# A change to a kernel

A Trainium2 kernel in raw Bass. Each change is traced through the code before it is run; then its result is given, and at the end why.

## The inputs

From the reference program:

~~~python
D_MODEL = 1024
BATCH = 1
SEQ = 256
DEPTH = 1
N_MIXERS = 2
ATT_HEADS = 8
ATT_HEAD_DIM = D_MODEL // ATT_HEADS
MOBA_BLOCK = 256
MOBA_TOPK = 3
MOBA_QUERY_CHUNK = 32
MLSTM_HEADS = 8
MLSTM_DV = D_MODEL // MLSTM_HEADS
MLSTM_DQK = MLSTM_DV // 2
MLSTM_CHUNK = 64
GATE_SOFTCAP = 15.0
D_FF = 4 * D_MODEL
RMS_EPS = 1e-6
N_ATTN_LAYERS = (DEPTH + N_MIXERS - 1) // N_MIXERS
N_MLSTM_LAYERS = DEPTH // N_MIXERS
DEPTH_2 = 2
CHUNK = 64
Q_BLOCK = 128
HEAD_DIM = 64
CONV_WIDTH = D_MODEL // 2
LRU_WIDTH = D_MODEL // 2
CONV_GROUPS = CONV_WIDTH // HEAD_DIM
LRU_HEADS = LRU_WIDTH // HEAD_DIM
SHORT_CONV_K = 3
LRU_CONV_K = 4
RG_C = 8.0
SB_HEADS = D_MODEL // HEAD_DIM
D_FF_2 = ((8 * D_MODEL // 3 + 255) // 256) * 256
N_MOD = 6
EPS = 1e-6
_drawn_inputs = setup_inputs
def setup_inputs(seed=0):
    out = dict(first_inputs(seed))
    for name, value in second_inputs(seed + 1).items():
        if name != "x":
            out[name + "_2"] = value
    return out
def setup_inputs(seed=0):
    import zlib
    import numpy as np
    out = dict(_drawn_inputs(seed))
    spreads = {}
    factors = {'l0_ada_b_2': 2.716,
     'l0_mix_norm_2': 8.0,
     'l0_conv_b_b_2': 64.0,
     'l0_rg_a_w_2': 3.487,
     'l0_rg_a_b_2': 64.0,
     'l0_rg_x_b_2': 64.0,
     'l0_ffn_norm_2': 64.0,
     'l1_ada_b_2': 4.141,
     'l1_mix_norm_2': 64.0,
     'l1_q_norm_2': 64.0,
     'l1_k_norm_2': 64.0,
     'l1_ffn_norm_2': 64.0,
     'l1_w_qkv_2': 2.669,
     'l1_w_out_2': 2.672}
    for name, (base, spread) in spreads.items():
        noise = np.random.default_rng([zlib.crc32(name.encode()), seed]).standard_normal(out[name].shape)
        drawn = base * np.exp(spread * noise) if base else spread * noise
        out[name] = __import__('jax').numpy.asarray(drawn.astype(out[name].dtype))
    for name, factor in factors.items():
        out[name] = (out[name] * factor).astype(out[name].dtype)
    return out
~~~

## The kernel

This version passes the check below. Parts that the changes do not touch are left out, as marked.

~~~python
from contextlib import ExitStack
import concourse.bass as bass
from concourse import mybir
F32 = mybir.dt.float32
F32R = mybir.dt.float32r
ALU = mybir.AluOpType
ACT = mybir.ActivationFunctionType
AX = mybir.AxisListType
P = 128
TOK = 256
NT = TOK // P
D = 1024
KB = D // P
CH = 512
HALF = 256
UNIT = 2048
PART = UNIT // 2
SLOTS = 4
EPS = 1e-6
NEG = -1e30
HEADS = 8
DH = D // HEADS
SB_HEADS = 16
SB_DH = D // SB_HEADS
# ... lines 25 to 30 left out
NJ_MLP = F_MLP // CH
NJ_SG = F_SG // 256
SC = P + TOK
U_QKV1 = 0
U_WO1 = U_QKV1 + 12
U_MLP = U_WO1 + 4
U_WIN = U_MLP + 4 * NJ_MLP
# ... lines 38 to 42 left out
U_END = U_SG1 + 3 * NJ_SG
# ... lines 44 to 63 stand in the diff
OUT_HI_FIRST = ((0, 1), (1, 1), (0, 0), (1, 0))
def plus(base, i, per):
    return base if i is None else i * per + base
def block_program(nc, a, out):
    ctx = ExitStack()
    with ctx:
        def sb(name, shape, dt=F32):
            return ctx.enter_context(nc.sbuf_tensor(name, shape, dt))
        def ps(name, shape):
            return ctx.enter_context(nc.psum_tensor(name, shape, F32))
        def sem(name):
            return ctx.enter_context(nc.semaphore(name))
# ... lines 76 to 78 left out
        ada_raw = sb("ada_raw", [P, 3, UNIT])
        mod = sb("mod", [P, 6 * D])
        gate_ffn = sb("gate_ffn", [P, D])
        x = sb("x", [P, NT, D])
        xn = sb("xn", [P, NT, D])
        aT = sb("aT", [P, 2, KB, TOK], F32R)
        aT_hi, aT_lo = aT[:, 0, :, :], aT[:, 1, :, :]
        hT_hi = sb("hT_hi", [P, 4, TOK], F32R)
        hT_lo = sb("hT_lo", [P, 4, TOK], F32R)
        gain = sb("gain", [P, 4, D])
        qk_gain = sb("qk_gain", [P, 2])
# ... lines 90 to 96 stand in the diff
        silu_c = sb("silu_c", [P, KB])
        rg_w = sb("rg_w", [P, 2, LB, P])
# ... lines 99 to 110 left out
        tokbuf = scratch[:, 0:2048].rearrange("p (c t n) -> p c t n", c=2, t=NT)
        qkT = scratch[:, 2048:6144].rearrange("p (b n) -> p b n", n=TOK)
# ... lines 113 to 124 stand in the diff
        qk_sq = xn_flat[:, 0:1024].rearrange("p (h d) -> p h d", d=SB_DH)
# ... lines 126 to 128 left out
        xr = lru_buf(ada_raw[:, 2, 1024:2048])
        gate_r = lru_buf(scratch[:, 7168:8192])
        gate_i = lru_buf(scratch[:, 8192:9216])
# ... lines 132 to 134 left out
        hbuf = scratch[:, 0:1024].rearrange("p (b n) -> p b n", n=TOK)
        gbuf = scratch[:, 1024:2048].rearrange("p (b n) -> p b n", n=TOK)
# ... lines 137 to 141 left out
        acc = ps("acc", [P, 4, CH])
        ub = ps("ub", [P, 2, CH])
        tp = ps("tp", [P, 2, CH])
# ... lines 145 to 155 left out
        def out_pairs(n):
            b = slice(2 * n, 2 * n + 2)
            if n < 2:
# ... lines 159 to 165 stand in the diff
            return banks.rearrange("p a (b n) -> p b a n", n=TOK)
# ... lines 167 to 176 left out
        hi_done = sem("hi_done")
# ... lines 178 to 184 stand in the diff
        ada_out = sem("ada_out")
        ada_gain_done = sem("ada_gain_done")
        consts = sem("consts")
        pool_chain = sem("pool_chain")
        dve_chain = sem("dve_chain")
        act_chain = sem("act_chain")
        cols_T = sem("cols_T")
        cols_done = sem("cols_done")
# ... lines 193 to 195 left out
        sq_done = sem("sq_done")
        rstd_done = sem("rstd_done")
        xn_done = sem("xn_done")
        nT_done = sem("nT_done")
        n_hi = sem("n_hi")
        n_lo = sem("n_lo")
        x_ready = sem("x_ready")
# ... lines 203 to 219 left out
        o_ready = sem("o_ready")
# ... lines 221 to 233 left out
        act_h = sem("act_h")
        h_ready = sem("h_ready")
# ... lines 236 to 241 left out
        hT_hi_done = sem("hT_hi_done")
        hT_lo_done = sem("hT_lo_done")
        lru_p = sem("lru_p")
        lru_conv = sem("lru_conv")
        lru_xr = sem("lru_xr")
# ... lines 247 to 249 left out
        lru_u = sem("lru_u")
        lru_tap = sem("lru_tap")
        lru_i = sem("lru_i")
        lru_t = sem("lru_t")
        lru_ix = sem("lru_ix")
# ... lines 255 to 264 left out
        qkv1, wo1, up1, down1 = (blocks(a[n][0]) for n in ("attn_w_qkv", "attn_w_o", "w_up", "w_down"))
# ... lines 266 to 268 left out
        ada_w = [blocks(a[f"l{n}_ada_w_2"]) for n in (0, 1)]
        ada_b = [a[f"l{n}_ada_b_2"].rearrange("(a n) -> a n", a=1) for n in (0, 1)]
# ... lines 271 to 273 left out
        C0 = {"qkv1": 0, "win": 4, "qkv2": 5}
        T0 = {"qkv1": 0, "win": 1, "qkv2": 2}
        SG_U = (U_SG0, U_SG1)
        S0 = {0: 0, 1: NJ_SG - 1}
# ... lines 278 to 283 left out
        def _(sp):
# ... lines 285 to 289 left out
            def proj_half(u, w, col, h, i=None, per=0):
                for q in range(2):
                    load_part(2 * u + q, CH, w[:, 4 * h + 2 * q:4 * h + 2 * q + 2, bass.ds(col, CH)], i, per)
            def proj(u, w, col, i=None, per=0):
                for h in range(2):
                    proj_half(u + h, w, col, h, i, per)
            def project_out(u, w, order):
                for n, (c, h) in enumerate(order):
                    proj_half(u + n, w, c * CH, h)
# ... lines 299 to 301 left out
            def proj_T_half(u, w, col, i=None, per=0):
                for q in range(2):
                    load_part(2 * u + q, HALF, w[:, 4 * q:4 * q + 4, bass.ds(col, HALF)], i, per)
            def proj_T(u, w, col, i=None, per=0):
# ... lines 306 to 310 left out
            def load_ada(slot, rb, cols_of, before=None, i=None, per=0):
                if before is not None:
# ... lines 313 to 319 stand in the diff
                sp.dma_start(x[:, t, :], a["x"][0, t * P:(t + 1) * P, :]).then_inc(x_loaded[t], 16)
# ... lines 321 to 340 left out
            sp.wait_ge(consts, 1)
            for g, name in enumerate(("l0_rg_a_w_2", "l0_rg_x_w_2")):
                for e in range(2):
# ... lines 344 to 368 stand in the diff
                    mlp_slice(2 + q, i)
            for h in range(2):
                down(U_WIN - 2 + h, down1, 4 * (NJ_MLP - 1) + 2 * h)
            sp.wait_ge(xn_done, 8)
# ... lines 373 to 382 left out
            def swiglu(layer):
                u = SG_U[layer]
                gate_up(u, layer, 0)
                def one(j, i=None, kb=None):
# ... lines 387 to 397 stand in the diff
                one(NJ_SG - 1)
                down(u + 3 * NJ_SG - 1, sg[layer][2], 2 * (NJ_SG - 1))
# ... lines 400 to 408 left out
            sp.wait_ge(stored, 16 * len(parts))
        @block.gpsimd
        def _(pool):
            n_chain = [0]
            def chained(ins):
# ... lines 414 to 422 stand in the diff
                    n_rstd[0] += 1
# ... lines 424 to 429 left out
            chained(pool.affine_select(out=ident[:, :], in_=ident[:, :], compare_op=ALU.not_equal, fill=1.0,
                                       base=0, pattern=[[-1, P]], channel_multiplier=1))
# ... lines 432 to 438 stand in the diff
                              allow_small_or_imprecise_dtypes=True))
            chained(pool.memset(sb_mask[:, :], 0.0))
            pool.affine_select(out=sb_mask[:, :], in_=sb_mask[:, :], compare_op=ALU.is_ge, fill=NEG, base=-1,
                               pattern=[[-1, P]], channel_multiplier=1).then_inc(consts, 1)
            for lo, n, q0 in ((0, P, 0), (P, TOK, P)):
                part = neg_dist[:, lo:lo + n]
                pool.affine_select(out=part, in_=part, compare_op=ALU.is_ge, fill=NEG, base=q0,
# ... lines 446 to 469 stand in the diff
            for last in (P - 1, SC - 1, SC + P - 1):
# ... lines 471 to 473 left out
        def _(act):
            n_chain = [0]
            def chained(ins):
                n_chain[0] += 1
                ins.then_inc(act_chain, 1)
                act.wait_ge(act_chain, n_chain[0])
# ... lines 480 to 484 left out
            def split_part(v, i=None, per=0):
                act.wait_ge(w_loaded[v % SLOTS], plus(16 * (v // SLOTS + 1), i, 16 * 2 * per // SLOTS))
                if v >= SLOTS:
                    act.wait_ge(w_used, plus(v - SLOTS + 1, i, 2 * per))
                act.activation(w_hi[:, v % SLOTS, :], w_raw[:, v % SLOTS, :], ACT.Copy).then_inc(hi_done, 1)
# ... lines 490 to 495 left out
            def norm(u, layer=None, parts=(0, 0, 0, 0)):
                k = n_norm[0]
                n_norm[0] += 1
                ada_parts(layer, parts[0], parts[1])
                for t in range(NT):
                    if k == 1 and t == 0:
                        continue
                    if k == 0:
                        act.wait_ge(x_loaded[t], 16)
# ... lines 505 to 514 stand in the diff
                    norm_hi(k, 0)
                if k in (0, 2):
                    split_hi(u + 1)
# ... lines 518 to 525 stand in the diff
                    if u is not None and g == 1:
                        split_hi(u)
                    act.wait_ge(nT_done, 4 * k + 2 * t + g + 1)
                    act.activation(aT_hi[:, 4 * g:4 * g + 4, t * P:(t + 1) * P],
                                   norm_banks(k, t)[g].rearrange("p (b n) -> p b n", n=P), ACT.Copy).then_inc(n_hi, 1)
            def post_norm(n, u_end):
                act.wait_ge(tile0_done, n + 1)
                row_square(0, acc_tile(0))
                if n == 0:
                    split_part(2 * u_end + 2)
                    act.wait_ge(x_ready, 1)
                    row_square(0, x[:, 0, :])
                act.wait_ge(w_used, parts_to(u_end))
                if n == 0:
# ... lines 540 to 545 stand in the diff
                for n in range(n0, n1):
                    c = ADA_ORDER[layer][n]
                    if layer and c == 10:
                        act.wait_ge(x_ready, 8)
                    act.wait_ge(ada_sum, 12 * layer + n + 1)
                    dst = mod[:, c * CH:(c + 1) * CH] if c < 10 else gate_ffn[:, (c - 10) * CH:(c - 9) * CH]
                    act.activation(dst, sum_bank(12 * layer + n), ACT.Copy).then_inc(ada_out, 1)
# ... lines 553 to 568 left out
            for step, n in ATT_STEPS:
# ... lines 570 to 593 left out
                elif step == "W":
                    act.wait_ge(pT_ready, n + 1)
                    act.activation(probT[:, n, :], tp[:, n % 2, 0:SC], ACT.Copy).then_inc(pT_copied, 1)
                elif step == "V":
                    act.wait_ge(o_ready, n + 1)
                    act.activation(aT_hi[:, n, :], o_bank[n][:, 0:TOK], ACT.Copy).then_inc(o_hi, 1)
# ... lines 600 to 605 stand in the diff
                split_hi(u + 3)
                act.wait_ge(h_T, 1)
                act.activation(hT_hi[:, :, :].rearrange("p (a b) n -> p a b n", a=2), blocks_in(acc[:, 0:2, :]),
                               ACT.Copy).then_inc(hT_hi_done, 1)
            def mlp_slice(u, j, i=None):
                split_hi(u + 2, i, 8)
                split_hi(u + 3, i, 8)
                act.wait_ge(w_used, parts_to(u + 2, i, 8))
                act.wait_ge(h_ready, plus(j, i, 2))
                act.wait_ge(hT_hi_done, plus(j, i, 2))
                act.activation(gbuf.rearrange("p (b a) n -> p b a n", a=2), blocks_of(ub[:, :, :]),
                               ACT.Relu).then_inc(act_h, 1)
                split_hi(u + 4, i, 8)
                split_hi(u + 5, i, 8)
                act.wait_ge(w_used, parts_to(u + 4, i, 8))
                act.wait_ge(act_h, plus(j + 1, i, 2))
                act.activation(hT_hi[:, :, :], gbuf, ACT.Square).then_inc(hT_hi_done, 1)
            mlp_first(U_MLP)
            mlp_slice(U_MLP + 2, 1)
# ... lines 625 to 643 stand in the diff
                    act.activation(uT[:, b:b + 4, :].rearrange("p (b a) n -> p b a n", a=2), blocks_of(acc[:, 2:4, :]),
# ... lines 645 to 683 left out
# ... lines 684 to 690 stand in the diff
            def swiglu(layer):
                u, j0, g0 = SG_U[layer], H0[layer], S0[layer]
                def hi(j, i=None):
                    act.wait_ge(h_ready, plus(j0 + j + 1, i, 2))
                    act.activation(hT_hi[:, hT_blocks(j), :], sg_h, ACT.Copy).then_inc(hT_hi_done, 1)
# ... lines 696 to 773 left out
        def _(dve):
            n_chain = [0]
            def chained(ins):
                n_chain[0] += 1
                ins.then_inc(dve_chain, 1)
                dve.wait_ge(dve_chain, n_chain[0])
            def split_lo(u, i=None, per=0):
                if u >= U_END:
                    return
                for v in range(2 * u, 2 * u + 2):
                    split_part(v, i, per)
            def split_part(v, i=None, per=0):
                if v == 1:
                    dve.wait_ge(hi0_done, 1)
                else:
                    dve.wait_ge(hi_done, hi_count(v, i, per))
                n = v % SLOTS
                dve.tensor_tensor(w_lo[:, n, :], w_raw[:, n, :], w_hi[:, n, :].bitcast(F32),
                                  ALU.subtract).then_inc(lo_done, 1)
# ... lines 793 to 795 left out
            def bank_lo(dst, hi, bank):
                return dve.tensor_tensor(dst, bank, hi.bitcast(F32), ALU.subtract)
# ... lines 798 to 895 left out
            def gated_norm_halves(n, u_end, g_mod, g, shift, out):
# ... lines 897 to 915 left out
                split_part(2 * u_end + 2)
# ... lines 917 to 929 stand in the diff
                dve.wait_ge(gain_loaded[g], 16)
                part = mod[:, c * D:(c + 1) * D]
                dve.scalar_tensor_tensor(part, part, 1.0, gain[:, g % 4, :], ALU.add, ALU.mult).then_inc(ada_gain_done, 1)
# ... lines 933 to 991 left out
            for step, n in ATT_STEPS:
# ... lines 993 to 1002 left out
                elif step == "T":
# ... lines 1004 to 1053 stand in the diff
            split_lo(U_WIN)
            dve.wait_ge(gain_loaded[3], 16)
            ada_gain(0, 1, 4)
# ... lines 1057 to 1063 stand in the diff
                                            cols[:, b, bias:bias + 1], ALU.mult, ALU.add)
                chained(ins)
            def conv_taps(dst, src, row, width):
                for s in range(1, width):
                    if s > 1:
                        chained(ins)
                    for b in range(LB):
                        w = cols[:, b, row + width - 1 - s:row + width - s]
                        ins = dve.scalar_tensor_tensor(dst[:, b, s:], src[:, b, :TOK - s], w, dst[:, b, s:],
                                                       ALU.mult, ALU.add)
                return ins
            for step, n in LRU_STEPS:
                if step == "L":
                    split_lo(U_WIN + n)
                elif step == "E" and n == 0:
# ... lines 1079 to 1088 stand in the diff
                    conv_last(xr, uT[:, 16:20, :], R_CONV_B, 4, R_CONV_BIAS)
                    conv_taps(xr, uT[:, 16:20, :], R_CONV_B, 4).then_inc(lru_xr, 1)
                elif step == "K":
                    dve.wait_ge(lru_tap, 1)
                    conv_taps(conv_a, uT[:, 4:8, :], R_CONV_A, 3).then_inc(lru_conv, 1)
# ... lines 1094 to 1104 left out
                elif step == "Y":
                    dve.wait_ge(lru_gelu, 1)
                    dve.tensor_tensor(lru_h, lru_h, uT[:, 12:16, :], ALU.mult).then_inc(lru_yb, 1)
                elif step == "R":
                    dve.wait_ge(lru_yb, 1)
# ... lines 1110 to 1119 stand in the diff
            dve.wait_ge(ada_gain_done, 2)
            gated_norm_halves(2, U_SG0, GATE_M, G_F, SH_F, 0)
            def swiglu(layer):
# ... lines 1123 to 1127 left out
                def first():
                    split_lo(u + 2)
                    dve.wait_ge(act_h, j0 + 1)
                    dve.tensor_tensor(sg_h, sg_silu, tp[:, :, TOK:], ALU.mult).then_inc(h_ready, 1)
                    split_lo(u + 3)
                    dve.wait_ge(hT_hi_done, j0 + 1)
# ... lines 1134 to 1141 stand in the diff
                        ada(*adas[0])
                    split_part(2 * v + 4, i, 6)
                    dve.wait_ge(g_rest, plus(g0 + j, i, 2))
                    dve.tensor_tensor(sg_gate, sg_gate, ub[:, :, 0:TOK], ALU.add).then_inc(g_sum, 1)
# ... lines 1146 to 1221 left out
        def _(pe):
# ... lines 1223 to 1318 left out
            def norm_T(k, t):
                for g, bank in enumerate(norm_banks(k, t)):
                    pe.wait_ge(xn_done, 4 * k + 2 * t + g + 1)
                    for b in range(4):
                        last = pe.transpose(bank[:, b * P:(b + 1) * P], xn[:, t, (4 * g + b) * P:(4 * g + b + 1) * P],
                                            ident[:, :])
                    last.then_inc(nT_done, 1)
            def project_T(u, h, banks, i=None, per=0):
                for q in range(2):
                    v = 2 * u + q
                    part_ready(v, i, per)
                    for f in range(2):
                        outp = banks[f][:, h * TOK:(h + 1) * TOK]
                        for k in range(4):
                            c, b = slice(k * HALF + f * P, k * HALF + (f + 1) * P), 4 * q + k
                            wh, wl = w_hi[:, v % SLOTS, c], w_lo[:, v % SLOTS, c]
                            pe.matmul(outp, wh, aT_hi[:, b, :], start=b == 0, stop=False)
                            pe.matmul(outp, wh, aT_lo[:, b, :], start=False, stop=False)
                            last = pe.matmul(outp, wl, aT_hi[:, b, :], start=False, stop=b == KB - 1)
                    last.then_inc(w_used, 1)
# ... lines 1339 to 1380 left out
            def entry(u, banks, gated=False, ada_parts=0):
# ... lines 1382 to 1395 left out
                for t in range(NT):
                    order = ((0, w_hi), (0, w_lo), (1, w_hi), (1, w_lo), (2, w_hi), (3, w_hi)) if gated else (
                        (0, w_hi), (1, w_hi), (0, w_lo), (1, w_lo), (2, w_hi), (3, w_hi))
                    for p, w in order:
# ... lines 1400 to 1403 left out
                            part_ready(2 * u + p)
# ... lines 1405 to 1415 stand in the diff
                            products(1, p, aT_lo, w_hi).then_inc(w_used, 1)
# ... lines 1417 to 1426 left out
            def hidden_T(h, out):
                n = h.shape[-1] // P
                for b in range(n):
                    for t in range(NT):
# ... lines 1431 to 1439 stand in the diff
                        lo_count=lo_count, parts=parts)
            def chunk_T(ct, before):
                if before:
                    pe.wait_ge(cT_a, before)
# ... lines 1444 to 1465 left out
            for step, n in ATT_STEPS:
# ... lines 1467 to 1504 left out
                elif step == "V":
# ... lines 1506 to 1511 left out
                    weighted(o_bank[n][:, 0:TOK], probT[:, n, :], vtok[:, 0, f], vtok[:, 1, f]).then_inc(o_ready, 1)
            ub_banks = ub[:, 0, :], ub[:, 1, :]
            tp_banks = tp[:, 0, :], tp[:, 1, :]
# ... lines 1515 to 1523 stand in the diff
                    project_T(u, 0, ub_banks)
                    pe.wait_ge(h_ready, 1)
                    hidden_T(htok, acc)
                    project_T(u + 1, 1, ub_banks)
                else:
                    hidden(u, i, 8)
                pe.wait_ge(hT_lo_done, plus(j, i, 2))
                down(u + 2, 0, i, 8, first=i is None)
                down(u + 3, 1, i, 8)
                pe.wait_ge(act_h, plus(j + 1, i, 2))
            mlp_slice(1)
# ... lines 1535 to 1557 stand in the diff
                        pe.wait_ge(cT_v, C0["win"] + 1)
                    if c == 3:
# ... lines 1560 to 1569 stand in the diff
                    y = 1 if n < 12 else 2
                    if n % 2 == 0:
# ... lines 1572 to 1577 stand in the diff
                    chunk_T(T0["win"], C0["win"])
                elif step == "G":
                    pe.wait_ge(small_loaded, 16 * 8)
                    pe.wait_ge(lru_xr, 1)
                    if n == 1:
                        pe.wait_ge(lru_r, 1)
                    for b in range(LB):
# ... lines 1585 to 1591 stand in the diff
                entry(u, tp_banks, gated=True)
                pe.wait_ge(ada_out, (16, 24)[layer])
# ... lines 1594 to 1610 left out
                one(NJ_SG - 1)
# ... lines 1612 to 1618 stand in the diff
                for q, k, lo in ((slice(0, P), slice(0, P), 0), (slice(P, TOK), slice(0, TOK), P)):
# ... lines 1620 to 1694 left out
~~~

## The check

Each version is built for the chip and then run in the instruction-level simulator with its race detector on. The run must end, and the outputs must be finite and agree with the reference within bounds. A version can fail by a data race, a semaphore race, a deadlock, NaN or inf, wrong values, a read of memory that it has not written, or a refusal by the build. The simulator fills memory that was never written with NaN and refuses most reads of bytes that still belong to an earlier tile.

## Change 1, to the kernel above

~~~diff
--- before.py
+++ after.py
@@ -44,20 +44,20 @@
 R_CONV_A, R_CONV_B, R_CONV_BIAS, R_RG_A, R_RG_X, R_LAMBDA, N_ROWS = 0, 3, 7, 8, 9, 10, 11
 def steps(text):
     return [(s[0], int(s[1:])) for s in text.split()]
-ATT_STEPS = steps("""L1 U0 H2 L2 U1 H3 E0 L3 U2 H4 T0 L4 U3 H5 L5 E1 X0 U4 H6 L6 Y0 U5 H7 E2 S0 L7 U6 H8 A0 S1 L8
-    U7 H9 E3 L9 W0 A1 S2 U8 H10 W1 L10 A2 S3 U9 H11 E4 W2 L11 A3 S4 U10 H12 W3 L12 A4 S5
-    U11 E5 A5 W4 S6 V0 V1 V2 V3 S7 W5 H13 L13 A6 A7 U12 W6 W7 V4 V5 V6 V7 H14 L14 U13 H15 L15
-    U14 H16 L16 U15""")
+ATT_STEPS = steps("""L1 U0 H2 L2 U1 H3 E0 L3 U2 H4 T0 L4 U3 H5 L5 E1 X0 G0 G1 U4 H6 L6 Y0 U5 H7 E2 S0 L7 G2 G3 G4 U6 H8 A0 S1 L8
+    U7 H9 E3 L9 W0 A1 S2 U8 H10 W1 G5 L10 A2 S3 G6 U9 H11 E4 W2 L11 A3 S4 G7 U10 H12 W3 G8 L12 A4 S5 G9 G10
+    U11 E5 A5 W4 S6 V0 V1 V2 V3 S7 W5 H13 L13 A6 A7 G11 G12 U12 W6 W7 V4 V5 V6 V7 H14 L14 G13 U13 H15 L15 G14
+    U14 H16 L16 G15 U15""")
 STICK_STEPS = steps("""H4 L4 H5 L5 Q0 R0 N0 H6 L6 H7 L7 P4 H8 L8 P5 T0 H9 L9 P6 H10 L10 P7 Q1 R1 N1 H11 L11 P8 H12 L12
     P9 T1 H13 L13 P10 H14 L14 P11 Q2 R2 N2 H15 L15 P12 H16 L16 P13 T2 H17 L17 P14 H18 L18 P15 Q3 R3 N3 H19 L19
     P16 S0 H20 M0 L20 G0 A0 P17 T3 S1 H21 M1 L21 G1 A1 P18 S2 W0 H22 M2 L22 G2 A2 C0 P19 S3 W1 H23 M3 L23 G3 A3 E4 C1
     P20 S4 W2 H24 M4 L24 G4 A4 C2 P21 S5 W3 V0 V1 H25 M5 L25 G5 A5 C3 O0 P22 S6 W4 V2 V3 H26 M6 L26 G6 A6 C4 O1
     P23 S7 W5 E5 H27 M7 L27 G7 A7 C5 P24 W6 H28 L28 C6 P25 W7 V4 V5 C7 O2 H29 L29 P26 V6 V7 O3 H30 L30
     P27 H31 L31 P28 H32 P29 H33 P30""")
-LRU_STEPS = steps("""B0 U0 H2 L2 U1 H3 B1 E0 L3 M0 U2 H4 T0 L4 C0 B2 B3 U3 H5 E1 L5 M1 U4 H6 G0 L6 B4 M2 U5 H7 G1 D0 E2 B5
-    L7 M3 U6 H8 B6 M4 L8 D1 U7 H9 L9 B7 Q0 E3 P0 U8 H10 Y0 L10 R0 J0 M5 U9 H11 E4 L11 K0 U10 H12 L12 Z0 M6
-    U11 H13 L13 M7 U12 H14 U13""")
-ADA_ORDER = (0, 1, 2, 3, 10, 11, 4, 5, 6, 7, 8, 9), (0, 1, 2, 3, 4, 5, 8, 9, 6, 7, 10, 11)
+LRU_STEPS = steps("""B6 U0 H2 L2 U1 H3 E0 L3 M6 U2 H4 T0 L4 C0 B7 U3 H5 E1 L5 U4 H6 G0 L6 U5 H7 G1 D0 E2 M7
+    L7 U6 H8 L8 D1 U7 H9 L9 Q0 E3 P0 U8 H10 Y0 L10 R0 J0 U9 H11 E4 L11 K0 W0 U10 H12 Z0 L12 Z1
+    U11 H13 L13 I0 W1 U12 H14 U13""")
+ADA_ORDER = tuple(range(12)), (0, 1, 2, 3, 4, 5, 8, 9, 6, 7, 10, 11)
 QKV_CHUNKS = (0, 2, 1, 3, 4, 5)
 WIN_CHUNKS = (4, 3, 1, 2, 0)
 OUT_LO_FIRST = ((0, 0), (1, 0), (0, 1), (1, 1))
@@ -90,7 +90,6 @@
         scratch = sb("scratch", [P, 10240])
         ident = sb("ident", [P, P])
         ones = sb("ones", [P, P])
-        zeros = sb("zeros", [P, CH], F32R)
         neg_dist = sb("neg_dist", [P, SC])
         sb_mask = sb("sb_mask", [P, P])
         cols = sb("cols", [P, LB, 16])
@@ -113,12 +112,16 @@
         vtok = scratch[:, 6144:8192].rearrange("p (t n) -> p t n", t=NT)
         uT = scratch[:, 2048:7168].rearrange("p (b n) -> p b n", n=TOK)
         prob = scratch[:, 8192:8192 + 4 * SC].rearrange("p (r n) -> p r n", r=4)
-        ada_slot = [ada_raw[:, 0, :], ada_raw[:, 1, :], scratch[:, 0:UNIT]]
+        mod_next = ada_raw[:, 1, :]
+        ada_slot = [ada_raw[:, 0, :], ada_raw[:, 2, :]] + [scratch[:, n * UNIT:(n + 1) * UNIT] for n in range(1, 5)]
+        ada_last = scratch[:, 0:UNIT]
         ada_flat = ada_raw[:, :, :].rearrange("p a n -> p (a n)")
         probT = ada_flat[:, 0:HEADS * SC].rearrange("p (h n) -> p h n", h=HEADS)
         rows = scratch[0:N_ROWS, 8192:8192 + LRU]
         c_rows = scratch[0:KB, 8192 + LRU:8192 + LRU + P]
         xn_flat = xn[:, :, :].rearrange("p t n -> p (t n)")
+        mix_slot = [ada_raw[:, 2, 0:D], ada_raw[:, 2, D:UNIT], xn[:, 0, :], xn[:, 1, :],
+                    ada_flat[:, UNIT + D:2 * UNIT], gate_ffn[:, :]]
         stick_w = scratch[:, 8192:8192 + 4 * SC].rearrange("p (r n) -> p r n", r=2)
         stick_wT = ada_flat[:, 0:SB_HEADS * SC].rearrange("p (h n) -> p h n", h=SB_HEADS)
         stick_keep, stick_left, stick_new = (gain[:, n, 0:2 * SC] for n in range(3))
@@ -159,7 +162,9 @@
                 return acc[:, n, :].rearrange("p (b n) -> p b n", n=TOK), hT_hi[:, b, :], hT_lo[:, b, :]
             return ub[:, n - 2, :].rearrange("p (b n) -> p b n", n=TOK), aT_hi[:, b, :], aT_lo[:, b, :]
         def sum_bank(m):
-            return (tp if m in (2, 3) else ub)[:, m % 2, :]
+            return (tp if m in (0, 1, 8, 9, 10, 11) else ub)[:, m % 2, :]
+        def ada_of(j, t):
+            return 3 * (j % 2) + t
         def blocks_in(banks):
             return banks.rearrange("p a (b n) -> p a b n", n=TOK)
         def blocks_of(banks):
@@ -178,7 +183,9 @@
         lo_done = sem("lo_done")
         w_used = sem("w_used")
         tile0_done = sem("tile0_done")
-        ada_loaded = [sem(f"ada_loaded{n}") for n in range(3)]
+        mix_loaded = [sem(f"mix_loaded{n}") for n in range(6)]
+        mix_used = sem("mix_used")
+        ada_loaded = [sem(f"ada_loaded{n}") for n in range(6)]
         ada_bias = sem("ada_bias")
         ada_used = sem("ada_used")
         ada_sum = sem("ada_sum")
@@ -313,7 +320,11 @@
                     sp.wait_ge(ada_used, plus(before, i, per))
                 layer, third = cols_of
                 src = ada_w[layer][:, bass.ds(rb, 1), third * UNIT:(third + 1) * UNIT]
-                sp.dma_start(ada_raw[:, slot:slot + 1, :], src).then_inc(ada_loaded[slot], 16)
+                sp.dma_start(ada_slot[slot].unsqueeze(1), src).then_inc(ada_loaded[slot], 16)
+            def load_mix(n):
+                if n >= 6:
+                    sp.wait_ge(mix_used, n - 5)
+                sp.dma_start(mix_slot[n % 6], ada_w[0][:, n // 2, n % 2 * D:(n % 2 + 1) * D]).then_inc(mix_loaded[n % 6], 16)
             def load_gain(n):
                 sp.dma_start(gain[:, n % 4, :], gains[n].partition_broadcast(P)).then_inc(gain_loaded[n], 16)
             def load_x(t):
@@ -344,25 +355,42 @@
                     q = slice(LRU_HEAD * e, LRU_HEAD * (e + 1))
                     small.append((rg_w[q, g, :, q], a[name].rearrange("(b e) i j -> e i b j", e=2)[e]))
             for c in range(2, 6):
-                (proj_T if c < 4 else proj)(U_QKV1 + 2 * c, qkv1, QKV_CHUNKS[c] * CH)
+                for h in range(2):
+                    u, col = U_QKV1 + 2 * c + h, QKV_CHUNKS[c] * CH
+                    if c < 4:
+                        proj_T_half(u, qkv1, col + HALF * h)
+                    else:
+                        proj_half(u, qkv1, col, h)
+                    if c == 2 and h == 0:
+                        sp.wait_ge(nT_done, 4)
+                    for n in ((0, 1), (2, 3), (4,), (5,), (6, 7), (8,), (9, 10), (11,))[2 * (c - 2) + h]:
+                        load_mix(n)
                 for dst, src in small[4 * (c - 2):4 * (c - 1)]:
                     sp.dma_start(dst, src).then_inc(small_loaded, 16)
             load_gain(1)
             load_gain(2)
             load_gain(3)
-            project_out(U_WO1, wo1, OUT_LO_FIRST)
+            for n, (c, h) in enumerate(OUT_LO_FIRST):
+                proj_half(U_WO1 + n, wo1, c * CH, h)
+                for m in ((12, 13), (14,), (15,), ())[n]:
+                    load_mix(m)
             proj(U_MLP, up1, 0)
             sp.wait_ge(o_ready, HEADS)
-            for third in range(3):
-                load_ada(third, 0, (0, third))
+            sp.wait_ge(mix_used, 16)
+            for j in range(2):
+                for t in range(2):
+                    load_ada(ada_of(j, t), j, (0, 1 + t))
             def mlp_slice(j, i=None):
                 u = U_MLP + 4 * j - 2
                 proj_T(u, up1, plus(j * CH, i, 2 * CH), i, 8)
-                load_ada(0, plus(j, i, 2), (0, 0), 3 * j - 2, i, 6)
+                if j > 1:
+                    load_ada(ada_of(j, 0), plus(j, i, 2), (0, 1), 3 * j - 4, i, 6)
                 down(u + 2, down1, plus(4 * j - 4, i, 8), i, 8)
-                load_ada(1, plus(j, i, 2), (0, 1), 3 * j - 1, i, 6)
+                if j > 1:
+                    load_ada(ada_of(j, 1), plus(j, i, 2), (0, 2), 3 * j - 4, i, 6)
                 down(u + 3, down1, plus(4 * j - 2, i, 8), i, 8)
-                load_ada(2, plus(j, i, 2), (0, 2), 3 * j, i, 6)
+                if j > 1:
+                    load_ada(ada_of(j, 2), plus(j - 2, i, 2), (1, 0), 3 * j - 4, i, 6)
             mlp_slice(1)
             with sp.Fori(0, (NJ_MLP - 2) // 2) as i:
                 for q in range(2):
@@ -387,11 +415,13 @@
                     v = u + 3 * j - 1
                     gate_up(v, layer, plus(256 * j, i, 512), i, 6)
                     if kb is not None:
-                        load_ada(0, plus(kb, i, 2), (1, 1), 31 + 2 * kb, i, 4)
+                        load_ada(0, plus(kb, i, 2), (1, 1), 23 + 2 * kb, i, 4)
                     down(v + 2, sg[layer][2], plus(2 * (j - 1), i, 4), i, 6)
                     if kb is not None:
-                        load_ada(1, plus(kb, i, 2), (1, 2), 32 + 2 * kb, i, 4)
+                        load_ada(1, plus(kb, i, 2), (1, 2), 24 + 2 * kb, i, 4)
                 one(1)
+                if layer == 0:
+                    sp.wait_ge(x_ready, 6)
                 with sp.Fori(0, (NJ_SG - 3) // 2) as i:
                     for q in range(2):
                         one(2 + q, i, q if layer == 0 else None)
@@ -414,9 +444,11 @@
                 n_chain[0] += 1
                 ins.then_inc(pool_chain, 1)
                 pool.wait_ge(pool_chain, n_chain[0])
-            def start_sums(layer, c0, c1):
-                chained(pool.memset(mod[:, c0:c1], 0.0))
-                pool.dma_start(mod[0:1, c0:c1], ada_b[layer][:, c0:c1]).then_inc(ada_bias, 16)
+            def start_sums(layer, third, dst=None):
+                c = slice(third * UNIT, (third + 1) * UNIT)
+                dst = mod[:, c] if dst is None else dst
+                chained(pool.memset(dst, 0.0))
+                pool.dma_start(dst[0:1, :], ada_b[layer][:, c]).then_inc(ada_bias, 16)
             n_rstd = [0]
             def row_rstd(tiles=(0, 1)):
                 for t in tiles:
@@ -432,7 +464,6 @@
             pool.memset(rg_w[:, :, :, :], 0.0).then_inc(consts, 1)
             row_rstd()
             pool.memset(ones[:, :], 1.0).then_inc(consts, 1)
-            pool.memset(zeros[:, :].bitcast(F32), 0.0).then_inc(consts, 1)
             chained(pool.iota(neg_dist[:, 0:P], pattern=[[1, P]], base=0, channel_multiplier=-1,
                               allow_small_or_imprecise_dtypes=True))
             chained(pool.iota(neg_dist[:, P:SC], pattern=[[1, TOK]], base=-P, channel_multiplier=-1,
@@ -446,24 +477,17 @@
                                    pattern=[[-1, n]], channel_multiplier=1).then_inc(consts, 1)
             for step, n in ATT_STEPS:
                 if step == "E" and n < 3:
-                    start_sums(0, n * UNIT, (n + 1) * UNIT)
+                    start_sums(0, n)
             row_rstd((0, 0, 1, 1))
+            pool.wait_ge(o_ready, HEADS)
+            pool.wait_ge(mix_used, 16)
+            start_sums(1, 0, mod_next)
             for _ in range(2):
                 row_rstd()
-            pool.wait_ge(xn_done, 12)
-            start_sums(1, 0, UNIT)
-            for step, n in LRU_STEPS:
-                if step == "P":
-                    pool.wait_ge(lru_u, 2)
-                    pool.tensor_tensor(uT[:, 4:8, :], uT[:, 4:8, :], uT[:, 8:12, :], ALU.mult).then_inc(lru_p, 1)
-                elif step == "D" and n == 0:
-                    pool.wait_ge(lru_i, 1)
-                    pool.wait_ge(lru_xr, 1)
-                    pool.tensor_tensor(gate_i, gate_i, xr, ALU.mult).then_inc(lru_ix, 1)
             row_rstd()
             pool.wait_ge(xn_done, 16)
-            start_sums(1, UNIT, 2 * UNIT)
-            start_sums(1, 2 * UNIT, 3 * UNIT)
+            start_sums(1, 1)
+            start_sums(1, 2)
             row_rstd()
             pool.wait_ge(ada_gain_done, 3)
             chained(pool.memset(stick_new, 0.0))
@@ -505,10 +529,10 @@
                     else:
                         act.wait_ge(x_ready, 2 * (k - 1) + t + 1)
                     row_square(t, x[:, t, :])
+                    if k == 4:
+                        split_part(2 * u + 2 + t)
                     if t == 0 or k in (2, 4):
                         ada_parts(layer, parts[1 + t], parts[2 + t])
-                    if t == 0 and k == 4:
-                        split_part(2 * u + 2)
                     if t == 0 and k in (0, 4):
                         norm_hi(k, 0, u if k == 0 else None)
                 if k in (2, 3, 5):
@@ -518,8 +542,6 @@
                 elif k in (3, 5):
                     split_hi(u + 1)
                     ada_parts(layer, parts[2], parts[3])
-                elif k == 4:
-                    split_part(2 * u + 3)
                 norm_hi(k, 1)
             def norm_hi(k, t, u=None):
                 for g in range(2):
@@ -540,6 +562,7 @@
                     act.wait_ge(post_scaled, 1)
                 row_square(1, acc_tile(1))
                 if n == 0:
+                    ada_parts(0, 0, 2)
                     split_part(2 * u_end + 3)
                     norm_hi(1, 0)
             def ada_parts(layer, n0, n1):
@@ -600,6 +623,7 @@
             post_norm(0, U_MLP)
             norm(U_MLP)
             def mlp_first(u):
+                ada_parts(0, 2, 4)
                 split_hi(u + 2)
                 act.wait_ge(w_used, parts_to(u + 2))
                 act.activation(gtok, tp[:, :, :], ACT.Relu).then_inc(act_h, 1)
@@ -625,19 +649,21 @@
             with act.Fori(0, (NJ_MLP - 2) // 2) as i:
                 for q in range(2):
                     mlp_slice(U_MLP + 6 + 4 * q, 2 + q, i)
-            ada_parts(0, 0, 4)
             split_hi(U_WIN)
             post_norm(1, U_WIN)
-            norm(U_WIN, 0, (4, 6, 10, 12))
+            norm(U_WIN, 0, (4, 6, 8, 8))
             for step, n in LRU_STEPS:
                 if step == "H":
                     split_hi(U_WIN + n)
                 elif step == "B":
-                    if n == 2:
+                    if n == 6:
+                        act.wait_ge(ada_used, 22)
+                        act.dma_start(ada_slot[0], ada_w[1][:, n, 0:UNIT]).then_inc(ada_loaded[0], 16)
+                    else:
                         act.wait_ge(cT1, T0["win"] + 1)
-                    if n >= 3:
-                        act.wait_ge(ada_used, 24 + n - 2)
-                    act.dma_start(ada_slot[n % 3], ada_w[1][:, n, 0:UNIT]).then_inc(ada_loaded[n % 3], 16)
+                        act.dma_start(ada_last, ada_w[1][:, n, 0:UNIT]).then_inc(ada_loaded[2], 16)
+                elif step == "W":
+                    ada_parts(0, 8 + 2 * n, 10 + 2 * n)
                 elif step == "E" and n == 1:
                     act.wait_ge(w_used, parts_to(U_WIN + 4))
                     b = 4 * WIN_CHUNKS[n]
@@ -684,7 +710,7 @@
                 elif step == "R":
                     act.wait_ge(lru_yb, 1)
                     act.activation(hT_hi[:, :, :], lru_h, ACT.Copy).then_inc(y_hi, 1)
-                elif step == "Z":
+                elif step == "Z" and n == 0:
                     act.wait_ge(lru_ya, 1)
                     act.activation(aT_hi[:, 0:LB, :], conv_a, ACT.Copy).then_inc(y_hi, 1)
             norm(U_SG0, 1, (0, 0, 2, 4))
@@ -917,13 +943,23 @@
                 norm_lo(1, 0)
                 split_part(2 * u_end + 3)
                 norm_lo(1, 1)
-            def ada(slot, loads, third, col, before, i=None, per=0, step=0, src=None):
+            def ada(slot, loads, third, col, before, i=None, per=0, step=0, src=None, dst=None):
                 dve.wait_ge(ada_loaded[slot], plus(16 * loads, i, 16 * step))
                 if before:
                     dve.wait_ge(ada_used, plus(before, i, per))
-                part = mod[:, third * UNIT:(third + 1) * UNIT]
-                dve.scalar_tensor_tensor(part, ada_raw[:, slot, :] if src is None else src, silu_c[:, bass.ds(col, 1)], part,
+                part = mod[:, third * UNIT:(third + 1) * UNIT] if dst is None else dst
+                dve.scalar_tensor_tensor(part, ada_slot[slot] if src is None else src, silu_c[:, bass.ds(col, 1)], part,
                                          ALU.mult, ALU.add).then_inc(ada_used, 1)
+            def ada_mix(n):
+                if n == 0:
+                    dve.wait_ge(cols_done, 2)
+                    dve.wait_ge(ada_bias, 16 * 3)
+                dve.wait_ge(mix_loaded[n % 6], 16 * (n // 6 + 1))
+                if n >= 2:
+                    dve.wait_ge(mix_used, n - 1)
+                part = mod[:, n % 2 * D:(n % 2 + 1) * D]
+                dve.scalar_tensor_tensor(part, mix_slot[n % 6], silu_c[:, n // 2:n // 2 + 1], part,
+                                         ALU.mult, ALU.add).then_inc(mix_used, 1)
             def ada_gain(layer, c, out):
                 dve.wait_ge(ada_out, out)
                 g = 4 + 2 * layer + (c == 4)
@@ -1004,50 +1040,64 @@
                     copy_T(qkT, T0["qkv1"], 4 * QKV_CHUNKS[n])
                 elif step == "S":
                     if n == 0:
-                        dve.wait_ge(consts, 6)
+                        dve.wait_ge(consts, 5)
                     att_max_of(n)
                 elif step == "A":
                     att_norm(n)
+                elif step == "G":
+                    ada_mix(n)
                 elif step == "V":
                     dve.wait_ge(o_hi, n + 1)
                     bank_lo(aT_lo[:, n, :], aT_hi[:, n, :], o_bank[n][:, 0:TOK]).then_inc(o_lo, 1)
             dve.wait_ge(gain_loaded[1], 16)
             dve.wait_ge(gain_loaded[2], 16)
+            dve.wait_ge(mix_used, 16)
             post_norm_plain(U_MLP, gain[:, 1, :], gain[:, 2, :])
-            def mlp_adas(j, i=None):
-                col = plus(j, i, 2)
-                return [(t, j + 1, t, col, max(3 * j + t - 2, 0), i, 6, 2) for t in range(3)]
+            def ada_third(j, t, i=None):
+                before = 3 * j - 2 + t if j > 1 else max(2 * j + t - 1, 0)
+                if t < 2:
+                    ada(ada_of(j, t), j // 2 + 1, 1 + t, plus(j, i, 2), before, i, 6, 1)
+                else:
+                    ada(ada_of(j, 2), j // 2, 0, plus(j - 2, i, 2), before, i, 6, 1, dst=mod_next)
             def mlp_first(u):
-                adas = mlp_adas(0)
                 split_lo(u + 2)
-                ada(*adas[0])
                 dve.wait_ge(act_h, 1)
                 dve.tensor_tensor(htok, gtok, gtok, ALU.mult).then_inc(h_ready, 1)
                 split_lo(u + 3)
-                ada(*adas[1])
                 dve.wait_ge(hT_hi_done, 1)
                 bank_lo(hT_lo[:, :, :].rearrange("p (a b) n -> p a b n", a=2),
                         hT_hi[:, :, :].rearrange("p (a b) n -> p a b n", a=2), blocks_in(acc[:, 0:2, :])).then_inc(hT_lo_done, 1)
-                ada(*adas[2])
+                ada_third(0, 0)
+            def mlp_second(u):
+                split_lo(u + 2)
+                ada_third(0, 1)
+                split_lo(u + 3)
+                dve.wait_ge(act_h, 2)
+                dve.tensor_tensor(hbuf, gbuf, gbuf, ALU.mult).then_inc(h_ready, 1)
+                split_lo(u + 4)
+                ada_third(1, 0)
+                split_lo(u + 5)
+                dve.wait_ge(h_ready, 2)
+                dve.wait_ge(hT_hi_done, 2)
+                bank_lo(hT_lo[:, :, :], hT_hi[:, :, :], hbuf).then_inc(hT_lo_done, 1)
+                ada_third(1, 1)
             def mlp_slice(u, j, i=None):
-                adas = mlp_adas(j, i)
-                ada(*adas[0])
+                ada_third(j, 0, i)
                 split_lo(u + 2, i, 8)
-                ada(*adas[1])
+                ada_third(j, 1, i)
                 split_lo(u + 3, i, 8)
                 dve.wait_ge(act_h, plus(j + 1, i, 2))
                 dve.wait_ge(hT_lo_done, plus(j, i, 2))
                 dve.tensor_tensor(hbuf, gbuf, gbuf, ALU.mult).then_inc(h_ready, 1)
                 split_lo(u + 4, i, 8)
-                ada(*adas[2])
+                ada_third(j, 2, i)
                 split_lo(u + 5, i, 8)
                 dve.wait_ge(h_ready, plus(j + 1, i, 2))
                 dve.wait_ge(hT_hi_done, plus(j + 1, i, 2))
                 bank_lo(hT_lo[:, :, :], hT_hi[:, :, :], hbuf).then_inc(hT_lo_done, 1)
-            dve.wait_ge(cols_done, 2)
-            dve.wait_ge(ada_bias, 48)
             mlp_first(U_MLP)
-            mlp_slice(U_MLP + 2, 1)
+            mlp_second(U_MLP + 2)
+            dve.wait_ge(ada_bias, 16 * 4)
             with dve.Fori(0, (NJ_MLP - 2) // 2) as i:
                 for q in range(2):
                     mlp_slice(U_MLP + 6 + 4 * q, 2 + q, i)
@@ -1057,7 +1107,6 @@
             dve.wait_ge(ada_gain_done, 1)
             post_norm(1, U_WIN, gain[:, 3, :], G_M, SH_M)
             split_lo(U_WIN + 1)
-            ada_gain(0, 4, 12)
             def conv_last(dst, src, row, width, bias):
                 for b in range(LB):
                     ins = dve.tensor_scalar(dst[:, b, :], src[:, b, :], cols[:, b, row + width - 1:row + width],
@@ -1079,10 +1128,19 @@
                     copy_chunk(U_WIN, acc[:, 1, :], T0["win"])
                 elif step == "T":
                     copy_T(uT, T0["win"], 4 * WIN_CHUNKS[n])
+                elif step == "M" and n == 6:
+                    ada(0, 5, 0, n, 22, dst=mod_next)
                 elif step == "M":
-                    if n == 0:
-                        dve.wait_ge(ada_bias, 64)
-                    ada(n % 3, 8 + n // 3 + 1, 0, n, 24 + n, src=ada_slot[n % 3])
+                    ada(2, 4, 0, n, 23, src=ada_last, dst=mod_next)
+                elif step == "I":
+                    ada_gain(0, 4, 10)
+                elif step == "P":
+                    dve.wait_ge(lru_u, 2)
+                    dve.tensor_tensor(uT[:, 4:8, :], uT[:, 4:8, :], uT[:, 8:12, :], ALU.mult).then_inc(lru_p, 1)
+                elif step == "D" and n == 0:
+                    dve.wait_ge(lru_i, 1)
+                    dve.wait_ge(lru_xr, 1)
+                    dve.tensor_tensor(gate_i, gate_i, xr, ALU.mult).then_inc(lru_ix, 1)
                 elif step == "C":
                     dve.wait_ge(cT_a, C0["win"] + 1)
                     dve.wait_ge(cT_v, C0["win"] + 1)
@@ -1110,10 +1168,11 @@
                     dve.wait_ge(y_hi, 1)
                     dve.tensor_tensor(hT_lo[:, :, :], lru_h, hT_hi[:, :, :].bitcast(F32),
                                       ALU.subtract).then_inc(y_lo, 1)
-                elif step == "Z":
+                elif step == "Z" and n == 0:
                     dve.wait_ge(lru_u, 3)
                     dve.wait_ge(lru_conv, 1)
                     dve.tensor_tensor(conv_a, conv_a, uT[:, 0:4, :], ALU.mult).then_inc(lru_ya, 1)
+                elif step == "Z":
                     dve.wait_ge(y_hi, 2)
                     dve.tensor_tensor(aT_lo[:, 0:LB, :], conv_a, aT_hi[:, 0:LB, :].bitcast(F32),
                                       ALU.subtract).then_inc(y_lo, 1)
@@ -1134,8 +1193,8 @@
                     b = hT_blocks(0)
                     bank_lo(hT_lo[:, b, :], hT_hi[:, b, :], blocks_in(acc[:, 0:1, :])[:, 0]).then_inc(hT_lo_done, 1)
                 def one(v, j, i=None, kb=None):
-                    adas = [] if kb is None else [(t, 12 + kb, 1 + t, plus(kb, i, 2),
-                                                   32 + 2 * kb + t, i, 4, 2) for t in range(2)]
+                    adas = [] if kb is None else [(t, 6 - t + kb, 1 + t, plus(kb, i, 2),
+                                                   24 + 2 * kb + t, i, 4, 2) for t in range(2)]
                     if j >= 2:
                         split_part(2 * v + 3, i, 6)
                     if adas:
@@ -1405,11 +1464,12 @@
                         products(t, p, aT_hi, w, p == 0 and w is w_hi)
                     if t == 0:
                         for p in range(4):
+                            if p == 2:
+                                if ada_parts:
+                                    pe.wait_ge(ada_out, ada_parts)
+                                norm_T(k, 1)
                             pe.wait_ge(n_lo, 4 * k + 1 + (p % 2 if gated else p // 2))
                             products(0, p, aT_lo, w_hi)
-                        if ada_parts:
-                            pe.wait_ge(ada_out, ada_parts)
-                        norm_T(k, 1)
                     elif not gated:
                         pe.wait_ge(n_lo, 4 * k + 3)
                         for p in range(2):
@@ -1431,9 +1491,6 @@
                         q = (b % 2) * TOK + t * P
                         last = pe.transpose(out[:, b // 2, q:q + P], h[:, t, b * P:(b + 1) * P], ident[:, :])
                 last.then_inc(h_T, 1)
-            def keep_warm(n):
-                for _ in range(n):
-                    pe.matmul(ub[:, 0, :], zeros[:, 0:P], zeros[:, :], start=True, stop=True)
             def out_unit(u, order, n, operand=None, lo_count=0, parts=(0, 1)):
                 c, h = order[n]
                 project(u + n, h, lambda t: acc[:, 2 * t + c, :], first=order[0][1], operand=operand, tile0=n == 3,
@@ -1515,9 +1572,20 @@
             def hidden(u, i, per):
                 for h in range(2):
                     project_T(u + h, h, ub_banks, i, per)
-            pe.wait_ge(consts, 3)
-            keep_warm(8)
+            def ada_sums(layer, n0, n1):
+                for n in range(n0, n1):
+                    c, m = ADA_ORDER[layer][n], 12 * layer + n
+                    if m >= 4:
+                        pe.wait_ge(ada_out, m - 1)
+                    of = mod_next if layer and c < 4 else mod
+                    pe.matmul(sum_bank(m), ones[:, :], of[:, c * CH:(c + 1) * CH], start=True,
+                              stop=True).then_inc(ada_sum, 1)
+            pe.wait_ge(consts, 2)
+            pe.wait_ge(mix_used, 16)
+            ada_sums(0, 0, 4)
+            pe.wait_ge(ada_out, 2)
             entry(U_MLP, tp_banks)
+            pe.wait_ge(ada_out, 4)
             def mlp_slice(j, i=None):
                 u = U_MLP + 4 * j - 2
                 if i is None:
@@ -1535,23 +1603,14 @@
             with pe.Fori(0, (NJ_MLP - 2) // 2) as i:
                 for q in range(2):
                     mlp_slice(2 + q, i)
-            def ada_sums(layer, n0, n1):
-                for n in range(n0, n1):
-                    c, m = ADA_ORDER[layer][n], 12 * layer + n
-                    if m >= 4:
-                        pe.wait_ge(ada_out, m - 1)
-                    pe.matmul(sum_bank(m), ones[:, :], mod[:, c * CH:(c + 1) * CH], start=True,
-                              stop=True).then_inc(ada_sum, 1)
-            pe.wait_ge(ada_used, 22)
-            ada_sums(0, 0, 4)
             pe.wait_ge(hT_hi_done, NJ_MLP)
             down(U_WIN - 2, 0, lo_count=NJ_MLP)
             down(U_WIN - 1, 1, final=True)
-            pe.wait_ge(ada_used, 24)
-            ada_sums(0, 4, 12)
-            first_unit(U_WIN, (acc[:, 0, :], acc[:, 1, :]), 12)
+            pe.wait_ge(ada_used, 22)
+            ada_sums(0, 4, 8)
+            entry(U_WIN, (acc[:, 0, :], acc[:, 1, :]), ada_parts=8)
             for step, n in LRU_STEPS:
-                if step == "U" and 0 < n < 10:
+                if step == "U" and 1 < n < 10:
                     c = n // 2
                     if c == 2:
                         pe.wait_ge(cT_a, C0["win"] + 1)
@@ -1560,10 +1619,7 @@
                         pe.wait_ge(lru_gelu, 1)
                     if c == 4:
                         pe.wait_ge(lru_i, 1)
-                    if c == 0:
-                        project(U_WIN + n, n % 2, lambda t: acc[:, t, :])
-                    else:
-                        project_T(U_WIN + n, n % 2, ub_banks if c == 4 else [acc[:, 2 * (c % 2) + p, :] for p in range(2)])
+                    project_T(U_WIN + n, n % 2, ub_banks if c == 4 else [acc[:, 2 * (c % 2) + p, :] for p in range(2)])
                 elif step == "U" and n >= 10:
                     if n == 10:
                         pe.wait_ge(lru_u, 2)
@@ -1572,6 +1628,8 @@
                         pe.wait_ge(y_hi, y)
                     out_unit(U_WOUT0, OUT_HI_FIRST, n - 10, (hT_hi, hT_lo) if n < 12 else None,
                              lo_count=y if n % 2 == 0 else 0)
+                elif step == "W":
+                    ada_sums(0, 8 + 2 * n, 10 + 2 * n)
                 elif step == "T":
                     pe.wait_ge(chunk_a, T0["win"] + 1)
                     pe.wait_ge(chunk_v, T0["win"] + 1)
@@ -1585,7 +1643,7 @@
                         last = pe.matmul(ub[:, b // 2, (b % 2) * TOK:(b % 2 + 1) * TOK], rg_w[:, n, b, :],
                                          xr[:, b, :], start=True, stop=True)
                     last.then_inc(lru_gate, 1)
-            pe.wait_ge(ada_used, 32)
+            pe.wait_ge(ada_used, 24)
             ada_sums(1, 0, 4)
             def swiglu(layer):
                 u, j0, g0 = SG_U[layer], H0[layer], S0[layer]
@@ -1612,7 +1670,7 @@
                 pe.wait_ge(hT_hi_done, j0 + NJ_SG)
                 down(u + 3 * NJ_SG - 1, (NJ_SG - 1) % 2, lo_count=j0 + NJ_SG, final=True)
             swiglu(0)
-            pe.wait_ge(ada_used, 48)
+            pe.wait_ge(ada_used, 40)
             ada_sums(1, 4, 8)
             entry(U_QKV2, (acc[:, 0, :], acc[:, 1, :]), ada_parts=20)
             def pair_scores(p):
~~~

### Trace

1. Hunks, in order.
- ATT_STEPS gains G0..G15. LRU_STEPS keeps only B6, B7, M6, M7, and adds W0, W1, I0, Z1. ADA_ORDER[0] becomes 0..11.
- `zeros` and keep_warm go. New views: `mod_next`, six `ada_slot`s, `ada_last`, six `mix_slot`s.
- `sum_bank` puts m = 0, 1, 8..11 in tp, the others in ub. New semaphores are `mix_loaded`, `mix_used` and six `ada_loaded`.
- SP loads 16 mix pieces during attention, then two or three ada pieces per MLP slice. It also gains waits on `mix_used` 16 and `x_ready` 6.
- Pool: `start_sums` takes a dst, one const goes, two LRU products move to DVE.
- ACT: `ada_parts` calls and `split_part` for k == 4 move. DVE: `ada_mix`, `ada_third`, `mlp_second`.
- PE: `norm_T(k, 1)` moves ahead of p == 2, `ada_sums` moves, U_WIN uses `entry`.

2. Mix bytes. probT is `ada_flat[:, 0:3072]`. Slot 4 is 3072:4096, slots 0 and 1 are 4096:6144, slots 2 and 3 are xn, slot 5 is gate_ffn. These are disjoint. Xn was last read by norm 0's transposes, and `sp.wait_ge(nT_done, 4)` precedes the first mix load. DVE waits for `mix_used` 16 before post_norm_plain. Where `row_square` puts its elementwise output is left out.

3. Mix counts. Load n reuses the slot of n-6, whose use is count n-5: `sp.wait_ge(mix_used, n - 5)`. Data waits are `16 * (n // 6 + 1)`. Parity n%2 shares a half of mod's first third, and `mix_used >= n-1` covers n-2. Every row 0..7 is added once in each half.

4. Can SP block DVE? Loads 6 and 7 follow unit 8 and need G0, G1, which stand after L5. Load 8 follows unit 9 and needs G2, after L7. Loads 9, 10 follow unit 10 and need G4. Load 11 follows unit 11 and needs G5, before L10. Loads 12, 13 follow unit 12 and need G7, before L12. Load 14 follows unit 13 and needs G8, before L12. Load 15 follows unit 14 and needs G9. No cycle. G0 also waits for `cols_done` 2, whose increments are left out. The three bias DMAs make 48, and the fourth is held behind `mix_used` 16, so no other increment can meet that wait.

5. Consts. Dropping zeros lowers every later count by one: PE 3 to 2, DVE 6 to 5. Printed increments are rg_w, ones, sb_mask and two neg_dist parts, five in all.

6. MLP ada ring (the use totals 22 and 24 fit NJ_MLP = 8). j = 0 uses slots 0, 1 (uses 1, 2). j = 1 uses slots 3, 4 (uses 3, 4). j = 2 uses slots 0, 1, 2 (uses 5..7), j = 3 slots 3, 4, 5 (8..10), j = 7 ends at 22. Reload waits are 3j-4: j = 2 gives 2, j = 3 gives 5 (4 needed), j = 4 gives 8 (7 needed). Expected loads j//2+1, or j//2 for t = 2, rise by one per loop trip. For j > 1 DVE `before` is 3j-2+t, exactly the preceding uses. Thirds 1 and 2 get rows 0..7; mod_next gets rows 0..5.

7. Rows 6 and 7. Slot 0 has 4 loads, so B6 is the fifth: `ada(0, 5, ...)`. Slot 2 has 3, and B7 raises its semaphore to 64: `ada(2, 4, ...)`. B6 waits for ada_used 22; B7 waits for cT1 before tokbuf is overwritten. Total 24. Swiglu then expects slot 0 load 6 and slot 1 load 5, which `6 - t + kb` gives. Reload waits 23+2kb and 24+2kb match the previous uses. Slot 1 now lies over xr; `sp.wait_ge(x_ready, 6)` puts the first reload after LRU output.

8. Buffers over scratch. Slots 2..5 are scratch 2048:10240. The first loads wait for `o_ready` 8, after qkT, vtok and prob are read. hbuf and gbuf use 0:2048. ACT's LRU writes follow its own wait for ada_used 22. The Pool memset of mod_next follows o_ready 8, so probT is dead, and DVE waits for bias 64 before adding. The homes of gtok, htok and the sg buffers are left out.

9. Sums before entry(U_MLP). m = 0, 1 go to tp, and `pe.wait_ge(ada_out, 2)` precedes the tp entry. m = 2, 3 go to ub, copied by ACT only in mlp_first. Could `norm_T(1, 1)` overwrite ub? `norm_banks` is left out. For the similar tp entry at U_SG0, the sums 14 and 15 also wait in ub with `ada_parts` 0, which points to acc for both tiles. The next ub use, in mlp_slice(1), follows `pe.wait_ge(ada_out, 4)`.

10. Moved `norm_T(k, 1)`. Ungated, only `n_lo` 4k+1 has been seen, so tile 0's second bank may still be read by DVE. Shared banks would race. In the U_QKV2 entry, ub sums are awaited only before tile 1, so tile 0 there is not in ub while the wait of 20 guards tile 1. The function takes t as well. This points to separate banks.

11. entry at U_WIN. Parts 2 and 3 use only w_hi before `norm_T(2, 1)`. ACT does `split_hi(u + 1)` before `norm_hi(k, 1)`. DVE does `split_lo(U_WIN + 1)` only after post_norm, so a wait for lo of those parts at that place would be a cycle. The order tuple leaves their w_lo products out, consistent with a hi-only wait; the condition is unprinted. Sums 4..7 use ub, and `ada_parts=8` protects the ub transposes.

12. W0 and W1. m = 8 waits for ada_out 7, m = 10 for 9, from ACT's W0. ACT reaches W1 after H13, which needs U11, issued by PE before its W1. DVE's I0 waits for 10, covering c = 8, 9. `ada_sums(1, 0, 4)` m = 13 waits for 12, so tp is read before the SG0 entry. ADA_ORDER[0] in natural order makes ada_out 4, 8, 10 match their readers.

13. Z split. ACT's Z0 needs DVE's Z0, and DVE's Z1 waits for y_hi 2. ACT's H12 already needs U10, so aT_hi is no longer read. P0 on DVE waits for lru_u 2 after E3; D0 waits for lru_i after G1. K0 later reads uT through lru_tap. No cycle appears.

14. k == 4: `split_part(2*u+3)` before `ada_parts` needs w_used 2u, which is met before PE's sums begin. The order loosens for the splits.

15. Weighing: every printed count closes. The riskiest access is the early `norm_T(k, 1)`, held only by separate banks per tile, as step 10 infers from `pe.wait_ge(ada_out, ada_parts)`; next is the U_WIN entry, held by `split_hi(u + 1)`. The forecast is that the version passes, with remaining doubt in unprinted lines.

Verdict before the run: it passes the check (chance of passing: 79 in 100).

### Result

The version passed the check. It also gave the right result on a Trainium2 chip.

## Why change 1 passed

A near version failed with a data race:

~~~text
RaceCondition: Single-core race (core 0)
WRITE(xn) without proper synchronization with prior op READ(xn) which is DVE instruction #145, but this WRITE is only synchronized with DVE instructions through #144.
Prior Instruction I-2463 : DVE TensorScalarPtr wait:S[mix_used]>=13 out=[dt.float32@mod_set:[[6144, 128], [1, 1024]]] in=[dt.float32@xn_set:[[2048, 128], [1, 1024]], dt.float32@silu_c_set+7:[[8, 128], [1, 1]], dt.float32@mod_set:[[6144, 128], [1, 1024]]] op0=AluOpType.mult reverse0=False op1=AluOpType.add reverse1=False apply_transpose=False is_tensor_scalar_addr=False is_scalar_tensor_tensor=True is_tensor_tensor_scan=False negate_second_output=False  update:S[mix_used]++1
[cut]
~~~

From that version to this one:

~~~diff
--- before.py
+++ after.py
@@ -1052,4 +1052,5 @@
             dve.wait_ge(gain_loaded[1], 16)
             dve.wait_ge(gain_loaded[2], 16)
+            dve.wait_ge(mix_used, 16)
             post_norm_plain(U_MLP, gain[:, 1, :], gain[:, 2, :])
             def ada_third(j, t, i=None):
~~~

The weak point is `xn`, lent out as `mix_slot` 2 and 3. In the near version DVE instruction #145 waits for `mix_used` 13, reads `silu_c` column 7 and takes `xn` at offset 0. That is `ada_mix(14)`: 14 % 6 = 2, `xn[:, 0, :]`, with its wait `n - 1` = 13. `ada_mix(15)` reads `xn[:, 1, :]` and waits only for 14, so it covers `ada_mix(13)` and not `ada_mix(14)`, whose completion can be counted from 15 upward. The writer is ordered only through #144. The message cuts its name; it is likely the first `xn` write of `post_norm_plain`.

`dve.wait_ge(mix_used, 16)` before `post_norm_plain` waits for all sixteen reads, closing both halves of `xn`. The same waits on SP, Pool and PE do not order DVE's own next write. The message shows that this DVE read had to be ordered before the later write; that DVE queue order alone would not do is inferred from the place of the repair, since the writer's name is cut. The Trainium skill's VectorE page says the DRAIN does not make a same-engine read-after-write safe; it does not state the case of a write after a read.

The trace in hindsight. The forecast was right. Step 2 decided it: "DVE waits for `mix_used` 16 before post_norm_plain", though it did not say why queue order falls short, and step 15 ranked other accesses as riskiest. Step 7 is false in "24+2kb match the previous uses": for kb = 0, slot 1 was last used at j = 6, t = 1, which is use 18; 24 is stricter and safe, and the match starts at kb = 1. Steps 4, 8, 9, 10 and 11 leaned on left-out lines, step 10 on a guess that the tiles have separate banks. The pass settles for the checker the doubts over `norm_T(k, 1)` and the `U_WIN` entry; the right result on the chip is separate evidence.

To carry over. When a live buffer is lent out as a load slot, check that a wait, direct or through another engine, or an explicit drain orders its next owner after the last borrowed read, even when reader and writer may share the DVE queue, because a chain of waits one use behind leaves the last reads uncovered.
